# A change to a kernel

A Trainium2 kernel in raw Bass. Each change is traced through the code before it is run; then its result is given, and at the end why.

## The inputs

From the reference program:

~~~python
D_MODEL = 1024
BATCH = 1
SEQ = 512
DEPTH = 1
HEAD_DIM = 64
RWKV_HEADS = 8
RWKV_DIM = RWKV_HEADS * HEAD_DIM
LORA_W = 64
LORA_A = 64
LORA_G = 128
RWKV_COLS = 3 * RWKV_DIM + LORA_W + LORA_A + LORA_G
ATTN_PATTERNS = ((128, 1), (512, 4), (2048, 16))
ATTN_HEADS_PER_GROUP = 4
ATTN_HEADS = ATTN_HEADS_PER_GROUP * len(ATTN_PATTERNS)
ATTN_DIM = ATTN_HEADS * HEAD_DIM
ATTN_COLS = 3 * ATTN_DIM
ATTN_OUT_DIM = ATTN_HEADS_PER_GROUP * HEAD_DIM
ROT_DIM = HEAD_DIM // 4
ROPE_THETA = 500000.0
N_BRANCH = 2
IN_COLS = RWKV_COLS + ATTN_COLS + N_BRANCH * D_MODEL
MOE_GROUPS = 4
EXPERTS_PER_GROUP = 8
N_EXPERTS = MOE_GROUPS * EXPERTS_PER_GROUP
TOP_K_INNER = 2
D_EXPERT = D_MODEL // 2
MOE_BLOCK = 128
NORM_EPS = 1e-6
GN_EPS = 64e-5
DEPTH_2 = 2
CHUNK = 64
N_HEADS_A = 8
N_IDX_HEADS = 8
D_IDX = 64
TOPK_MAX = 256
Q_BLOCK = 128
N_HEADS_B = 8
N_PAST_CHUNKS = 8
BAND = (N_PAST_CHUNKS + 1) * CHUNK
REL_LO = -(CHUNK - 1)
REL_HI = 256
N_REL = REL_HI - REL_LO + 1
EPS = 1e-6
def setup_inputs(seed=0):
    out = dict(first_inputs(seed))
    for name, value in second_inputs(seed + 1).items():
        if name != "x":
            out[name + "_2"] = value
    return out
def setup_inputs(seed=0):
    import zlib
    import numpy as np
    out = dict(_drawn_inputs(seed))
    spreads = {}
    factors = {'gn_w': 2.832,
     'q_norm_g': 8.0,
     'k_norm_g': 8.0,
     'b_merge': 4.344,
     'b_router_group': 4.395,
     'b_router_expert': 3.527,
     'g_mix_2': 8.0,
     'b_in_2': 7.071,
     'qn_a_2': 8.0,
     'kn_a_2': 8.0,
     'qn_b_2': 8.0,
     'kn_b_2': 8.0,
     'rel_bias_2': 8.0,
     'g_ffn_2': 6.74}
    for name, (base, spread) in spreads.items():
        noise = np.random.default_rng([zlib.crc32(name.encode()), seed]).standard_normal(out[name].shape)
        drawn = base * np.exp(spread * noise) if base else spread * noise
        out[name] = jnp.asarray(drawn.astype(out[name].dtype))
    for name, factor in factors.items():
        out[name] = (out[name] * factor).astype(out[name].dtype)
    return out
~~~

## The kernel

This version passes the check below. Parts that the changes do not touch are left out, as marked.

~~~python
import itertools
from contextlib import ExitStack
import numpy as np
import concourse.bass as bass
from concourse import mybir
F32 = mybir.dt.float32
I32 = mybir.dt.int32
F32R = mybir.dt.float32r
BF16 = mybir.dt.bfloat16
ALU = mybir.AluOpType
ACT = mybir.ActivationFunctionType
AX = mybir.AxisListType.X
M, AD, SU, MX = ALU.mult, ALU.add, ALU.subtract, ALU.max
# ... lines 14 to 76 left out
    def up(self, name, *label, by=1):
        self.counts[name] = self.counts.get(name, 0) + by
        if label:
            self.also(name, *label)
        return self.handle(name), by
# ... lines 82 to 86 left out
    def at(self, *label):
        if not self.known:
            return None, 0
        name, value = self.known[label]
        return self.handle(name), value
    def now(self, name):
        return self.handle(name), self.counts.get(name, 0)
# ... lines 94 to 104 left out
class Engine:
    def __init__(self, e):
        self.e, self.seen = e, {}
    def wait_ge(self, sem, value):
        if value > 0 and self.seen.get(id(sem), 0) < value:
            self.seen[id(sem)] = value
            self.e.wait_ge(sem, value)
    def branch(self, flag):
        return self.e.If(self.e.value_load(flag, min_val=0, max_val=1024) > 0)
    def matmul(self, *a, **k):
        return self.e.matmul(*a, **k)
    def transpose(self, *a, **k):
        return self.e.transpose(*a, **k)
    def activation(self, *a, **k):
        return self.e.activation(*a, **k)
    def tensor_tensor(self, *a, **k):
        return self.e.tensor_tensor(*a, **k)
    def tensor_scalar(self, *a, **k):
        return self.e.tensor_scalar(*a, **k)
    def scalar_tensor_tensor(self, *a, **k):
        return self.e.scalar_tensor_tensor(*a, **k)
# ... lines 126 to 131 left out
    def tensor_copy(self, *a, **k):
        return self.e.tensor_copy(*a, **k)
# ... lines 134 to 157 left out
HP = [slice(0, 64), slice(64, 128)]
NW, NH = 4, 3
BASE = 16512
AT_CON, AT_COLB, AT_SMALL, AT_X, AT_H, AT_RING, AT_HALF, AT_FREE, TOP = (0, 1808, 2096, 2816, 6912, 15104, 19200, 25344,
                                                                       53200)
SIDE_BANKS = (4, 5, 6, 7)
GEMM_BANKS = (0, 1, 2, 3)
def program(nc, T, out):
    ctx = ExitStack()
    marks = Marks(nc, ctx)
    up, landed, also, at, now = marks.up, marks.landed, marks.also, marks.at, marks.now
    psum = ctx.enter_context(nc.psum_tensor("psum", [128, 8, 512], F32))
    def bank(i):
        return psum[:, i, :]
# ... lines 172 to 222 left out
    def tile_view(buf, n):
        w, nk, _ = tiles[n]
# ... lines 225 to 242 left out
    for L in range(2):
# ... lines 244 to 251 left out
        G_gate2.append(chunks_of(w2, [((3784, 2760)[n] + half * 512 + q * 256, 256) for half in range(2)
# ... lines 253 to 255 left out
        part = []
        for k0, chs in zip((0, 12), FF):
            ups = [(c0, w, [chunks_of(wgu, [(u * 2816 + c0, w)])[0] for u in range(2)]) for c0, w in chs]
            nk = sum(w for _, w in chs) // 128
            part.append((ups, nk, chunks_of(wdn[k0 * 128:(k0 + nk) * 128, :], HALVES)))
        G_ffn.append(part)
# ... lines 262 to 268 left out
    rk = Area(AT_FREE)
    US = rk("US", 14, 512)
    yH = [sb(f"yH{p}", AT_FREE + (8 + p) * 512, 512, dt=F32R) for p in range(4)]
    yL = [sb(f"yL{p}", AT_FREE + (4 + p) * 512, 512, dt=F32R) for p in range(4)]
    gup, Vn1, gnw, gnb = rk("gup", 512), rk("Vn1", 512), rk("gnw", 4, 64), rk("gnb", 4, 64)
    zr = Area(AT_RING + 3 * 1024, AT_HALF)
    Vn = [zr("Vn0", 512), Vn1]
    z_rope, z_ss, z_g = zr("z_rope", 3, 2 * 8 * 8), zr("z_ss", 4, 8), {who: zr(f"z_g{who}", 16) for who in ("q", "k")}
    Zst = sb("Zst", AT_HALF + 4096, 4, 512)
    bon, mean, var = rk("bon", 8), rk("mean", 8), rk("var", 8)
    AT_LATE = rk.lo
    lora, omka, om = rk("lora", 2, 512), rk("omka", 4), rk("om", 14)
# ... lines 281 to 318 stand in the diff
    v_rows = nc.dram_tensor("v_rows", [512, 768], F32).ap()
    qk_rows = nc.dram_tensor("qk_rows", [2, 6, 128, 512], F32).ap()
    gate_rows = nc.dram_tensor("gate_rows", [4, 4, 128, 512], F32).ap()
    qT, kT = sb("qT", AT_HALF + 2048, 6, 512), sb("kT", AT_H + 5120, 6, 512)
    toe = sb("toe", AT_H, 640)
    Vrow, Vmid, Vres = sb("Vrow", AT_H + 1024, 4, 256), sb("Vmid", AT_H + 2048, 3, 256), sb("Vres", AT_H + 3072, 4, 512)
# ... lines 325 to 340 left out
    e1, o1, o2, t32, inv = ex("e1", 4, 32), ex("o1", 4, 32), ex("o2", 4, 32), ex("t32", 4, 32), ex("inv", 4, 4)
# ... lines 342 to 394 left out
    MODULATION = [(m_in0, m_acc0, m_turn0, 512), (m_in1, m_acc1, m_turn1, 1024)]
    n4_xn, n4_ht = sb("n4_xn", AT_FREE, 4, 1024), sb("n4_ht", AT_FREE + 4096, 2, 512)
    TURN_BANKS, OUT_BANKS, GATE_BANKS = (4, 5), (6, 7), (2, 3)
    class Attention:
# ... lines 399 to 420 left out
        def end(self, u):
# ... lines 422 to 441 left out
    def attention1_order():
# ... lines 443 to 457 left out
        for t in range(20):
# ... lines 459 to 470 left out
            for step, *which in special.get(t, []):
                if step in ("joint", "permute", "spread"):
                    banks[step, *which] = turn_bank(),
                yield step, *which, *banks.get((step.removesuffix("_out"), *which), ())
    jobs = []
    for kind in ("b", "a"):
        for hp in range(4):
            for tb in range(4):
# ... lines 479 to 488 left out
                jobs.append(dict(pieces=[piece_], c=tb * 128, out=o, first=tb == 0, end=tb == 3, tb=tb, hp=hp,
                                 key=(kind, hp), acc=hp % 2))
    A2 = []
    for L in range(2):
        b2s = Area(at_scratch)
        A2.append(Attention(f"a2{L}", jobs, b2s, b2s, 512, 4, 3, 2, ((0, 1), (0, 1))))
    stage2 = [b2s(f"stage2{i}", 512) for i in range(2)]
    SLOT_PARTS = ((0, 2), (2, 16))
# ... lines 497 to 503 stand in the diff
        for n, (tag, ci, ch) in enumerate(WOVEN):
            for ti in range(len(ch.tiles)):
                for j in range(4):
                    yield [("gemm", n, ti, j)] + ([("spill", *full)] if full else [])
                    full = (n, j) if ti == len(ch.tiles) - 1 else None
# ... lines 509 to 514 left out
    EARLY = ("cum", "cl", "gain", "key", "kds", "Kt", "ka", "Bb", "Aa")
    def early_steps(pr):
# ... lines 517 to 520 left out
        for x in EARLY:
            for d in range(2):
                yield "early", pr, d, x
    def front_order():
        early = lambda *xs: [("early", 0, d, x) for x in xs for d in range(2)]
        after = {(0, 0): [],
                 (0, 1): [("U", 0), ("shift", 12), ("shift", 13)],
                 (1, 0): [("x",)],
                 (1, 1): [("tables",), ("lora", 0, 0, 0)],
                 (1, 2): [("lora", 0, 0, 1), ("early", 0, 0, "cum")],
                 (1, 3): [("U", 1), ("lora", 0, 1, 0), ("shift", 4), ("kk", 0, "squares")],
                 (2, 0): [("lora", 0, 1, 1), ("early", 0, 1, "cum"), ("kk", 0, "sums"), ("shift", 5)],
                 (2, 1): [("kk", 0, "root")] + early("cl") + [("shift", 6)],
                 (2, 2): [("kk", 0, "inverse")] + early("gain", "key") + [("shift", 7)],
# ... lines 535 to 541 stand in the diff
            for ti in range(len(ch.tiles)):
                yield "rkv", ci, ti
                yield from after[ci, ti]
    def recurrence_order():
        woven, events, sums = woven_steps(), [], []
        def more():
# ... lines 548 to 552 left out
            for x in next(woven, []):
                yield x
                if x[0] == "spill" and WOVEN[x[1]][0] in "qk":
                    assert not events
                    sums.append(x[1:])
        def event(bank_free):
            if events and (bank_free or events[0][0] != "turn"):
                yield events.pop(0)
        yield from front_order()
        for n in range(8):
            yield from more()
            if n == 3:
                yield "values", 0
        for pr in range(4):
            i0 = 5 if pr else 8
            if pr:
                yield "begin", pr
# ... lines 570 to 586 stand in the diff
                    yield from x
            else:
                for _ in range(2):
# ... lines 590 to 602 stand in the diff
                yield from event(False)
            for x in early:
                yield x
        assert not events and not sums
    BETWEEN = {**{1 + i: ("norming", 3, i) for i in range(9)}, 11: ("gated", 3), 12: ("gated_out", 3), 13: ("turned", 3),
               14: ("turned_out", 3)}
# ... lines 609 to 611 left out
    HEADS = {"qi": (Zq, 8, 1), "ki": (ks[:, :, 128:192], 1, 0), "ka": (ks[:, :, 0:64], 1, 0), "qa": (vb, 8, 2),
# ... lines 613 to 668 left out
    def tensor_program(pe):
        free = {b: [] for b in range(8)}
        def clear(b):
            for label in free[b]:
                pe.wait_ge(*at(*label))
# ... lines 674 to 678 left out
        def gemm_tile(tag, ci, ch, ti, banks, stay, pair, ready=None):
            _, k0, nk = ch.tiles[ti]
# ... lines 681 to 685 left out
        def gemm_rows(tag, ci, ch, ti, banks, pair, ready):
            n, k0, nk = ch.tiles[ti]
            H, L = tile_view(halfH[half_of[n]], n), tile_view(halfL[half_of[n]], n)
# ... lines 689 to 708 left out
        def gemm_bank(tag, ci, ch, ti, j, banks, stay, pair, ready=None):
            n, k0, nk = ch.tiles[ti]
            H, L = tile_view(halfH[half_of[n]], n), tile_view(halfL[half_of[n]], n)
# ... lines 712 to 792 left out
        def each(o, left, right):
            for c in range(8):
                cc = slice(c * 64, c * 64 + 64)
                for h in HP:
                    i = pe.matmul(o[h, cc], left[h, cc], right[h, cc], start=True, stop=True)
            return i
        def turned(o, x):
            for c in range(8):
                cc = slice(c * 64, c * 64 + 64)
                for h in HP:
                    i = pe.matmul(o[h, cc], x[h, cc], ist[h, :], start=True, stop=True)
            return i
        def rkv_tile(ci, ti):
            run(gemm_tile("rkv", ci, G_rkv[ci], ti, GEMM_BANKS, "weights", x_of, lambda k: ("n1", "L", k)))
        def rw_kk(pr, x):
            if x == "sums":
                pe.wait_ge(*at("masks"))
                pe.wait_ge(*at("kk2", pr))
                clear(Y_BANK)
                for t in range(4):
                    i = pe.matmul(bank(Y_BANK)[:, 2 * t:2 * t + 2], SL[0]["t1"][:, t * 128:(t + 1) * 128],
                                  K("blk")[:, 0:128:64], start=True, stop=True)
                i.then_inc(*up("rw_pe", "kk_sum", pr))
                free[Y_BANK] = [("kk_sqrt", pr)]
            if x == "spread":
                clear(Y_BANK)
                pe.wait_ge(*at("kk_inverse", pr))
                for t in range(4):
                    for h in range(2):
                        i = pe.matmul(bank(Y_BANK)[HP[h], t * 128:(t + 1) * 128],
                                      kk_n[:, t, h:h + 1].to_broadcast([128, 64]), ident, start=True, stop=True)
                i.then_inc(*up("rw_pe", "kk_spread", pr))
                free[Y_BANK] = [("kk_normed", pr)]
        def rw_lora(pr, d, n):
            b, h, name = ADA_BANK, HP[n], ("lw", "a")[n]
# ... lines 828 to 830 left out
            pe.matmul(bank(b), lora[h, d, pr * 128:(pr + 1) * 128], US[h, 12, :], start=True,
                      stop=True).then_inc(*up(f"rw_pe{d}", "pe", pr, d, name))
            free[b] = [("ev", pr, d, name)]
        def rw_values(pr):
            b = ADA_BANK
            clear(b)
            pe.wait_ge(*at("us", 8 + pr))
            turned(bank(b), US[:, 8 + pr, :]).then_inc(*up("rw_pe", "v_turned", pr))
# ... lines 839 to 856 stand in the diff
                clear(b)
# ... lines 858 to 871 stand in the diff
            b = CHAIN_BANKS[0][1]
            clear(b)
            pe.wait_ge(*at("rk2", pr))
            for c in range(8):
                for h in HP:
                    i = pe.matmul(bank(b)[h, c:c + 1], SL[0]["t1"][h, c * 64:c * 64 + 64], col("rk", pr)[h, :],
                                  start=True, stop=True)
            i.then_inc(*up("rw_pe", "bonus", pr))
            free[b] = [("bon", pr)]
# ... lines 881 to 918 stand in the diff
                i.then_inc(*up("rw_pe", "Y_done", pr))
                free[Y_BANK] = [("Y", pr)]
        def rw_gemm(n, ti, j):
            tag, ci, ch = WOVEN[n]
            gemm_bank(tag, ci, ch, ti, j, GEMM_BANKS, "weights" if tag == "g" else "tokens", x_of)
        def a1_turn(who, ci, j):
            turn(("a1", who, ci), Zst, j, Y_BANK, ("a1", who, ci, "rope"), [("a1", who, ci, "o", j)])
        def rw_gated(pr):
            b = CHAIN_BANKS[0][1]
            clear(b)
            for c in range(8):
                for h in range(2):
                    i = pe.matmul(bank(b)[HP[h], c * 64:c * 64 + 64], US[:, 13, c * 64:c * 64 + 64],
                                  gup[:, (2 * pr + h) * 64:(2 * pr + h) * 64 + 64], start=True, stop=True)
            i.then_inc(*up("rw_pe", "gate", pr))
            free[b] = [("Y_gated", pr)]
        def rw_turned(pr):
            b = CHAIN_BANKS[1][1]
            clear(b)
            pe.wait_ge(*at("Y_gated", pr))
            turned(bank(b), US[:, pr, :]).then_inc(*up("rw_pe", "y_turned", pr))
# ... lines 940 to 1171 left out
        def expert_up(j):
            u = j % 2
            pe.wait_ge(*at("XT", j, 1))
            for n in range(2):
# ... lines 1176 to 1178 left out
                for k in range(8):
                    for h in range(2):
                        W = wslot[(6 * j + 2 * n + h) % 8].rearrange("p (k n) -> p k n", k=8)
# ... lines 1182 to 1190 left out
        def expert_down(j):
# ... lines 1192 to 1209 left out
            for n in range(2):
                for k in range(4):
                    for h in range(2):
                        W = wslot[(6 * j + 4 + h) % 8].rearrange("p (k n) -> p k n", k=4)
# ... lines 1214 to 1260 left out
        def projection(L):
            tag, n_side = f"p{L}", 0
            ready = {"ki": "twice", "ka": "twice", "qi": "rope", "qa": "rope", "qb": "scale", "kb": "scale"}
            for step, *args in projection_order(L):
# ... lines 1265 to 1270 left out
                if step == "turn":
# ... lines 1272 to 1274 left out
                    Z = Zk if who in ("ki", "ka") else HEADS[who][0]
                    turn((tag, who), Z, j, b, (tag, who, ready[who]), [(tag, who, "o", j)])
                if step == "score":
                    tb, hp = args
                    bs, w = [SIDE_BANKS[(n_side + h) % 4] for h in range(2)], (tb + 1) * 128
# ... lines 1280 to 1356 left out
    def scalar_program(ac):
# ... lines 1358 to 1415 left out
        def raw_norm(tag, xn, ht, shift, spare, first, second, first_tile, last):
# ... lines 1417 to 1432 left out
            for k in range(8):
                ac.wait_ge(*at(tag, "ht", k))
                ac.activation(hH[:, k, :], ht[:, k % 2, :], IDENT, bias=shift(k)).then_inc(*up("norm_act", tag, "H", k))
# ... lines 1436 to 1441 left out
        def rw_kk(pr, x):
            if x == "root":
                ac.wait_ge(*at("kk_sum", pr))
                ac.activation(kk_n.rearrange("p t h -> p (t h)"), bank(Y_BANK)[:, 0:8], SQRT).then_inc(*up("rw_act", "kk_sqrt", pr))
        def rw_lora(pr, d, n):
            name = ("lw", "a")[n]
            ac.wait_ge(*at("pe", pr, d, name))
            ac.activation(SL[d][name], bank(ADA_BANK), SIG,
                          bias=col(("wd0", "ag0")[n], 4 * d + pr)).then_inc(*up(f"rw_act{d}", "ev", pr, d, name))
        def rw_values(pr):
# ... lines 1452 to 1456 left out
            ac.activation(Vn[pr % 2], bank(ADA_BANK), COPY).then_inc(*up("rw_act", "Vn", pr))
        def rw_early(pr, d, x):
            A, s = f"rw_act{d}", SL[d]
            if x == "cum":
                ac.wait_ge(*at("ev", pr, d, "cum"))
                ac.activation(s["e1"], s["cum"], EXP, scale=-DECAY).then_inc(*up(A, "ev", pr, d, "e1"))
                ac.activation(s["e3"], s["cum"], EXP, scale=DECAY).then_inc(*up(A, "ev", pr, d, "e3"))
            if x == "cl":
# ... lines 1465 to 1480 stand in the diff
                ac.wait_ge(*at("var_ms", pr))
                ac.activation(var, var, SQRT).then_inc(*up("rw_act", "var_root", pr))
        def rw_turned(pr):
            ac.wait_ge(*at("y_turned", pr))
            ac.activation(yH[pr], bank(CHAIN_BANKS[1][1]), COPY).then_inc(*up("rw_act", "yH", pr))
        spilled, turned_last = [0], [None]
# ... lines 1487 to 1515 left out
        def a1_ms(who, ci):
            ac.wait_ge(*at("a1", who, ci, "ms"))
            H = 8 - 4 * ci
            ac.activation(z_ss[:, :, 0:H], z_ss[:, :, 0:H], SQRT).then_inc(*up("hd_act", "a1", who, ci, "root"))
        def a1_turn(who, ci, j):
# ... lines 1521 to 1523 left out
            src = bank(Y_BANK)
            if 4 * ci + j >= 2:
                o, src = o.rearrange("p (r i) -> p r i", r=4), src.rearrange("p (i r) -> p r i", r=4)
# ... lines 1527 to 1550 left out
        def attention(A):
            for t in range(A.n + A.lag + 5):
                yield t
                if t < A.n and A.last(t):
# ... lines 1555 to 1558 left out
                    for h in range(2):
                        S = A.S[:, n % A.n_s, h, 0:A.width[n]]
# ... lines 1561 to 1563 left out
                if 0 <= u < A.n:
# ... lines 1565 to 1568 left out
                    if A.joint(u):
                        o = A.PT[:, u % A.n_p, :, 0:w]
                        src = bank(TURN_BANKS[u % 2])[:, 0:2 * w].rearrange("p (h x) -> p h x", h=2)
                    else:
                        o, src = A.PT[:, u % A.n_p, 0, 0:w], bank(TURN_BANKS[0])[:, 0:w]
                    ac.activation(o, src, COPY).then_inc(*up("at_act", A.tag, "pt", u, 0))
# ... lines 1575 to 1785 left out
    def vector_program(ve):
# ... lines 1787 to 1831 left out
        def raw_norm(tag, xn, ht, scale, shift, banks, first_tile, last, between=None):
# ... lines 1833 to 1919 left out
        def rw_kk(pr, x):
            t1 = SL[0]["t1"]
            if x == "squares":
                for d in range(2 if pr else 0):
                    ve.wait_ge(*at("ev", pr - 1, d, "Aa"))
                ve.wait_ge(*at("us", 4 + pr))
                ve.tensor_scalar(kk, US[:, 4 + pr, :], col("kk", pr), None, M).then_inc(*up(R_))
                ve.wait_ge(*now(R_))
                ve.tensor_tensor(t1, kk, kk, M).then_inc(*up(R_, "kk2", pr))
# ... lines 1929 to 1933 left out
            if x == "spread":
                ve.wait_ge(*at("kk_spread", pr))
                ve.tensor_tensor(kk, kk, bank(Y_BANK), M).then_inc(*up(R_, "kk_normed", pr))
        def rw_early(pr, d, x):
            D, s = f"rw_dve{d}", SL[d]
            ve.wait_ge(*now(D))
            if x == "cum":
                ve.wait_ge(*at("ev", pr, d, "lw"))
                if d == 0:
                    j = ve.tensor_tensor_scan(s["cum"], K("reset"), s["lw"], 0.0, M, AD)
                else:
                    j = ve.tensor_tensor_scan(s["cum"][:, ::-1], K("reset"), s["lw"][:, ::-1], 0.0, M, AD)
                j.then_inc(*up(D, "ev", pr, d, "cum"))
            elif x == "cl":
                ve.tensor_tensor(s["lw"], s["cum"], s["lw"], SU).then_inc(*up(D, "ev", pr, d, "cl"))
            elif x == "gain":
                ve.wait_ge(*at("ev", pr, d, "a"))
                ve.wait_ge(*now(R_))
                ve.tensor_scalar(s["t1"], s["a"], col("ka", pr), omka[:, pr:pr + 1], M, AD).then_inc(*up(D))
            elif x == "key":
                ve.tensor_tensor(s["t1"], s["t1"], US[:, 4 + pr, :], M).then_inc(*up(D))
            elif x == "kds":
                if d == 0:
                    ve.wait_ge(*now(R_))
                    ve.tensor_copy(kds, s["t1"]).then_inc(*up(D))
                else:
                    ve.wait_ge(*now("rw_dve0"))
                    ve.tensor_tensor(kds, kds, s["t1"], AD).then_inc(*up(D))
            elif x == "Kt":
                ve.wait_ge(*at("ev", pr, d, "e3"))
                ve.tensor_tensor(s["Kt"], s["t1"], s["e3"], M).then_inc(*up(D))
            elif x == "ka":
                ve.wait_ge(*now(R_))
                ve.tensor_tensor(s["t1"], kk, s["a"], M).then_inc(*up(D))
            elif x == "Bb":
# ... lines 1969 to 1975 stand in the diff
                ve.wait_ge(*at("Y_done", pr - 1))
            ve.wait_ge(*at("us", pr))
            for d in range(2):
                D, R, e1 = f"rw_dve{d}", G_[d]["R"], SL[d]["e1"]
                ve.wait_ge(*at("ev", pr, d, "e1"))
                ve.tensor_copy(ends[d], e1[:, 63:512:64] if d == 0 else e1[:, 0:512:64]).then_inc(*up(D))
                ve.tensor_tensor(R, US[:, pr, :], e1, M).then_inc(*up(D, "ev", pr, d, "R"))
        def rw_prep(pr, d, i):
# ... lines 1984 to 1990 stand in the diff
                if name == "Dt":
                    ve.tensor_tensor(by_chunk(s["Lt"]), by_chunk(b), repeat_rows(K(("OU", "OL")[d]), 8),
                                     M).then_inc(*up(D, "ev", pr, d, "Lt"))
            elif i == 13:
                ve.wait_ge(*now(D))
                ve.tensor_tensor(by_chunk(s["R0"]), by_chunk(s["Dt"]), repeat_rows(ist, 8),
                                 AD).then_inc(*up(D, "ev", pr, d, "R0"))
            elif i >= 14:
# ... lines 1999 to 2011 stand in the diff
                    ve.tensor_tensor(s["t1"], US[:, pr, :], kds, M).then_inc(*up(R_, "rk2", pr))
        def rw_bonus(pr):
            ve.wait_ge(*at("bonus", pr))
            ve.tensor_copy(bon, bank(CHAIN_BANKS[0][1])[:, 0:8]).then_inc(*up(R_, "bon", pr))
        def rw_loop(pr, d, s, part):
# ... lines 2017 to 2036 stand in the diff
                if s:
                    ve.scalar_tensor_tensor(out=Sn, in0=bn, scalar=end, in1=sp_[d], op0=M,
                                            op1=AD).then_inc(*up(D, "S", pr, d, s))
                else:
                    ve.tensor_scalar(Sn, bn, end, None, M).then_inc(*up(D, "S", pr, d, s))
        def rw_norming(pr, i):
            Y, t3 = US[:, pr, :], US[:, 4 + pr, :]
            Yc, tc = by_chunk(Y), by_chunk(t3)
            ve.wait_ge(*now(R_))
            if i == 0:
                ve.wait_ge(*at("Y_done", pr))
                ve.tensor_copy(Y, bank(Y_BANK)).then_inc(*up(R_, "Y", pr))
            elif i == 1:
# ... lines 2050 to 2052 left out
            elif i == 2:
                ve.tensor_tensor(Yc, Yc, repeat_cols(mean, 64), SU).then_inc(*up(R_))
            elif i == 3:
                ve.tensor_tensor(t3, Y, Y, M).then_inc(*up(R_))
            elif i == 4:
# ... lines 2058 to 2060 left out
                ve.tensor_tensor(tc, by_chunk(Vn[pr % 2]), repeat_cols(bon, 64), M).then_inc(*up(R_, "t3", pr))
            elif i == 5:
# ... lines 2063 to 2070 left out
            elif i == 8:
                ve.tensor_tensor(Y, Y, t3, AD).then_inc(*up(R_, "Y_sum", pr))
        def rw_gated(pr):
            ve.wait_ge(*at("gate", pr))
            ve.wait_ge(*at("Y_sum", pr))
            ve.tensor_tensor(US[:, pr, :], US[:, pr, :], bank(CHAIN_BANKS[0][1]), M).then_inc(*up(R_, "Y_gated", pr))
        def rw_turned(pr):
            ve.wait_ge(*at("yH", pr))
            ve.tensor_tensor(yL[pr], bank(CHAIN_BANKS[1][1]), yH[pr].bitcast(F32), SU).then_inc(*up(R_, "yL", pr))
# ... lines 2080 to 2084 left out
        def a1_sum(who, ci, t):
            Z, H = a1_z(ci)
# ... lines 2087 to 2089 left out
        def a1_ms(who, ci):
            Z, H = a1_z(ci)
            ve.wait_ge(*now(H_))
            ve.tensor_scalar(z_ss[:, :, 0:H], z_ss[:, :, 0:H], 1.0 / 64, EPS, M, AD).then_inc(*up(H_, "a1", who, ci, "ms"))
        def a1_scale(who, ci, t):
            Z, H = a1_z(ci)
# ... lines 2096 to 2101 left out
        def a1_gain(who, ci):
            ve.wait_ge(*at("gqk_in"))
            Z, H = a1_z(ci)
            gained(Z, H, z_g[who])
        def a1_rope_(who, ci, half):
            for n in range(2):
                ve.wait_ge(*at("t1", "sin", n))
            Z, H = a1_z(ci)
# ... lines 2110 to 2138 left out
        def rope(tag, who, Z, H, tmp, half=None):
# ... lines 2140 to 2142 left out
            t1, t2 = z[:, :, :, 0:8], z[:, :, :, 8:16]
            co, si = (x[:, ts, :].unsqueeze(2).to_broadcast([128, nt, H, 8]) for x in (cs, sn))
            ve.wait_ge(*now(H_))
            ve.tensor_tensor(a, t1, co, M).then_inc(*up(H_))
# ... lines 2147 to 2149 left out
            ve.tensor_tensor(t1, t1, si, M).then_inc(*up(H_))
            ve.wait_ge(*now(H_))
            ve.tensor_tensor(t2, c, t1, AD).then_inc(*up(H_))
            ve.wait_ge(*now(H_))
            ve.tensor_tensor(t1, a, b, SU).then_inc(*up(H_, *((tag, who, "rope") if half != 0 else ())))
# ... lines 2155 to 2262 left out
        def route():
            ve.tensor_scalar(ix4, K("iota", 0, 4), -1.0, 4.0, M, AD).then_inc(*up(O_))
            ve.tensor_copy(sums16[:, 0, :], K("before")).then_inc(*up(O_))
# ... lines 2266 to 2286 left out
            for t in range(4):
                ve.max(top8[:, t, :], e1[:, t, :]).then_inc(*up(O_))
# ... lines 2289 to 2291 left out
            for t in range(4):
                ve.match_replace(o2[:, t, :], find[:, t, :], e1[:, t, :], SENT).then_inc(*up(O_))
# ... lines 2294 to 2324 left out
        def shares():
            ve.memset(find[:, :, 1:2], -SENT).then_inc(*up(O_))
            ve.wait_ge(*now(O_))
            for t in range(4):
                ve.match_replace(o1[:, t, :], find[:, t, :], e1[:, t, :], SENT).then_inc(*up(O_))
# ... lines 2330 to 2352 left out
            left, rest = over, (o1, o2)
            for c in range(3):
                ve.wait_ge(*now(O_))
                ve.tensor_copy(share[:, c, :], left.rearrange("p a b -> p (a b)")).then_inc(*up(O_, *(("share",) * (c == 2))))
                if c < 2:
# ... lines 2358 to 2360 left out
                    left = rest[c]
# ... lines 2362 to 2369 left out
        def slot_shares():
# ... lines 2371 to 2374 left out
            for h in range(2):
                ve.tensor_copy(gslot[HP[h], :], shared[HP[h], :, h]).then_inc(*up(O_, *(("gslot",) * h)))
# ... lines 2377 to 2472 left out
        def projection(L):
            tag, n_side, n_r, D = f"p{L}", 0, 0, H_
            for step, *args in projection_order(L):
                who = args[0] if args else None
                Z, H, _ = HEADS.get(who, (None, None, None))
# ... lines 2478 to 2690 left out
    def pool_program(po):
# ... lines 2692 to 2699 left out
        for h in range(2):
            for buf, src in ((gnw, "gnw"), (gnb, "gnb")):
                row = T[src][h:h + 1, :].to_broadcast([64, 256]).rearrange("p (a b) -> p a b", a=4)
                po.dma_start(buf[HP[h], :, :], row).then_inc(*landed("lora"))
        also("lora", "lora_in")
        po.dma_start(t_pi, T["pos1"]).then_inc(*landed("pos1", "t1", "pos_in"))
        po.wait_ge(*at("lsplit", FIRST_WOVEN - 1))
        for who, src in (("q", "q_norm_g"), ("k", "k_norm_g")):
            po.dma_start(z_g[who], T[src][:, 0:16].to_broadcast([128, 16])).then_inc(*landed("gqk"))
        also("gqk", "gqk_in")
        def modulation(L, n):
            m_in, _, _, w = MODULATION[L]
# ... lines 2712 to 2726 left out
        po.wait_ge(*at("Y_done", 3))
# ... lines 2728 to 2797 left out
    def sync_program(sp):
        def load(n):
# ... lines 2800 to 2803 left out
            for src, o in pieces:
                dst = tile_view(ring[r], n)[:, :, o:o + src.shape[-1]]
                sp.dma_start(dst, src.rearrange("(k p) n -> p k n", p=128)).then_inc(*landed(f"ring{r}"))
            also(f"ring{r}", "tile_in", n)
        def expert_tile(i):
            j, part, h = i // 6, i % 6 // 2, i % 2
            src = T[("w_gate", "w_up", "w_down")[part]][0, 2 * j + h]
            nk = (8, 8, 4)[part]
            dst, src = wslot[i % 8].rearrange("p (k n) -> p k n", k=nk), src.rearrange("(p k) n -> p k n", p=128)
            if i in (8, 9):
                sp.wait_ge(*at("gate_half"))
                sp.dma_start(dst[:, 0:4, :], src[:, 0:4, :]).then_inc(*landed(f"wslot{i % 8}"))
# ... lines 2816 to 2821 left out
            sp.dma_start(dst, src).then_inc(*landed(f"wslot{i % 8}", "expert_in", i))
        def second_halves():
            sp.wait_ge(*at("gu", 0, 0))
            for i in (8, 9):
                dst = wslot[i % 8].rearrange("p (k n) -> p k n", k=8)
                src = T["w_up"][0, i - 6].rearrange("(p k) n -> p k n", p=128)
                sp.dma_start(dst[:, 4:8, :], src[:, 4:8, :]).then_inc(*landed(f"wslot{i % 8}", "expert_in", i))
# ... lines 2829 to 2894 left out
    with ctx:
        block = ctx.enter_context(nc.Block())
        @block.tensor
        def _(e):
            tensor_program(Engine(e))
        @block.vector
        def _(e):
            vector_program(Engine(e))
        @block.scalar
        def _(e):
            scalar_program(Engine(e))
        @block.gpsimd
        def _(e):
            pool_program(Engine(e))
        @block.sync
        def _(e):
            sync_program(Engine(e))
def kernel(**inputs):
# ... lines 2913 to 2947 left out
    T = {k: nc.dram_tensor(f"in_{k}", x.shape, mybir.dt.from_np(x.dtype), kind="ExternalInput").ap()
# ... lines 2949 to 2953 left out
~~~

## The check

Each version is built for the chip and then run in the instruction-level simulator with its race detector on. The run must end, and the outputs must be finite and agree with the reference within bounds. A version can fail by a data race, a semaphore race, a deadlock, NaN or inf, wrong values, a read of memory that it has not written, or a refusal by the build. The simulator fills memory that was never written with NaN and refuses most reads of bytes that still belong to an earlier tile.

## Change 1, to the kernel above

~~~diff
--- before.py
+++ after.py
@@ -281,38 +281,40 @@
     rk.lo += -rk.lo % 16
     U = sb("U", rk.lo, 14, 514)
     n1_xn = sb("n1_xn", 44000, 4, 1024)
-    OUTS = ("R", "W1T", "U1", "Mrb", "Mrk", "Bn", "Kn")
+    OUTS = ("R", "H", "Mrb", "Mrk", "Bn", "Kn")
     G_ = [{}, {}]
-    for n, d in [("R", 0), ("W1T", 0), ("Bn", 1), ("Mrb", 0), ("Mrk", 0), ("Bn", 0), ("Kn", 0),
-                 ("R", 1), ("W1T", 1), ("U1", 1), ("Mrb", 1), ("Mrk", 1), ("U1", 0), ("Kn", 1)]:
+    for n, d in [("R", 0), ("Ab", 0), ("Bn", 1), ("Mrb", 0), ("Mrk", 0), ("Bn", 0), ("Kn", 0),
+                 ("R", 1), ("Ab", 1), ("H", 1), ("Mrb", 1), ("Mrk", 1), ("H", 0), ("Kn", 1)]:
         G_[d][n] = rk(f"{n}{d}", 512)
     ends = [rk(f"ends{d}", 8) for d in range(2)]
     kk_n = rk("kk_n", 4, 2)
     st = [rk(f"st{d}", 2, 64) for d in range(2)]
     sp_ = [rk(f"sp{d}", 64) for d in range(2)]
     SA = [rk(f"SA{d}", 64) for d in range(2)]
+    Wt = [rk(f"Wt{d}", 64) for d in range(2)]
     m_in0, m_acc0, m_turn0 = [rk(f"m_in0{i}", 512) for i in range(2)], rk("m_acc0", 512), rk("m_turn0", 512)
     stage = [rk(f"stage{i}", 512) for i in range(2)]
     spare = [rk(f"slot{i}", 512) for i in range(14)] + [sb(f"slot{14 + i}", AT_X + 512 * i, 512) for i in range(8)]
     kk, kds = spare[20], spare[21]
-    SL = []
+    SL, AB = [], []
     for d in range(2):
         s = spare[10 * d:10 * d + 10]
-        SL.append(dict(lw=s[0], cum=s[1], a=s[2], e3=s[3], t1=s[4], Aa=s[5], Bb=s[6], Kt=s[7], An=s[8], e1=s[9],
-                       MakT=s[0], Dm=s[1], Dt=s[2], Lt=s[3], R0=s[4], D2=s[5], Dt2=s[6], D4=s[7], R1=s[9],
-                       QT=s[2], GT=s[6], H=s[1], KV=s[5]))
+        SL.append(dict(lw=s[0], cum=s[1], a=s[2], e3=s[3], t1=s[4], Bb=s[6], Kt=s[7], MakT=s[8], e1=s[9],
+                       Dm=s[1], Dt=s[2], Lt=s[3], R0=s[4], Dt2=s[6], D4=s[7], R1=s[9], QT=s[2], GT=s[6]))
+        AB.append((s[5], G_[d]["Ab"]))
     PRODS = [("Dt2", "Dm", "Dt", None, "Dt"), ("D2", "Dt", "Dm", None, "Dt"), ("R0a", "D2", "R0", "R0", "D2"),
              ("D4", "Dt2", "D2", None, "D2"), ("R1a", "D4", "R0", "R0", "D4"), ("R1b", "D4", "R1", "R0", "R1a"),
              ("R1c", "D4", "R1", "R0", "R1b"), ("QT", "R1", None, None, "R1c"), ("GT", "Lt", "QT", None, "QT"),
-             ("Ha", "GT", "R1", "R1", "GT"), ("Hb", "GT", "H", "R1", "Ha"), ("KV", "MakT", "Vn", None, "GT"),
-             ("Hc", "GT", "H", "R1", "Hb"), ("U1", "H", "KV", None, "Hc"), ("W1T", "An", "H", None, "Hc")]
-    BY_ACT = ("Dt2", "D2", "D4", "QT", "GT", "KV", "U1", "W1T")
+             ("Ha", "GT", "R1", "R1", "GT"), ("Hb", "GT", "H", "R1", "Ha"), ("Hc", "GT", "H", "R1", "Hb")]
+    BY_ACT = ("Dt2", "D2", "D4", "QT", "GT")
     INTO = {"R0a": "R0", "R1a": "R1", "R1b": "R1", "R1c": "R1", "Ha": "H", "Hb": "H", "Hc": "H"}
     MASKS = [("MakT", "Kt", "Aa", ("US", "LS")), ("Mrb", "Bb", "R", ("UI", "LI")), ("Mrk", "Kt", "R", ("UI", "LI")),
              ("Dm", "Aa", "Bb", ("DL", "DU")), ("Dt", "Bb", "Aa", ("DU", "DL"))]
     CHAIN_BANKS = ((4, 4), (5, 5))
     Y_BANK, ADA_BANK = 6, 7
-    def piece(d, name):
+    def piece(pr, d, name):
+        if name in ("Aa", "D2"):
+            return AB[d][(pr + (name == "D2")) % 2]
         return G_[d][name] if name in OUTS else SL[d][name]
     oH = [sb(f"oH{n}", AT_FREE + n * 512, 512, dt=F32R) for n in range(2)]
     oL = [sb(f"oL{n}", AT_FREE + 1024 + n * 512, 512, dt=F32R) for n in range(2)]
@@ -497,7 +499,7 @@
     TURN = {"qi": (qiT, None), "ki": (kiT, None), "ka": (kaT, 1), "qa": (qaT, 0), "qb": (qbT, 2), "kb": (kbT, 3)}
     def gain_of(L, g):
         return None if g is None else col(f"gab{L}", g) if g % 2 else g8[:, 1 + 2 * L + g // 2:2 + 2 * L + g // 2]
-    TURNS = [("An", "Aa"), ("Bn", "Bb"), ("Kn", "Kt")]
+    TURNS = [("Bn", "Bb"), ("Kn", "Kt")]
     N_PREP = 14 + len(PRODS)
     def woven_steps():
         full = None
@@ -535,7 +537,7 @@
                  (2, 3): [("kk", 0, "spread")] + early("kds") + [("U", 2), ("shift", 0)] + early("Kt"),
                  (3, 0): early("ka", "Bb", "Aa"),
                  (3, 1): [("begin", 0), ("shift", 1), ("shift", 2)],
-                 (3, 2): [("prep", 0, d, i) for i in (5, 6) for d in range(2)] + [("shift", 3)],
+                 (3, 2): [("prep", 0, d, 6) for d in range(2)] + [("shift", 3)],
                  (3, 3): [("prep", 0, d, 7) for d in range(2)] + [("U", 3)] +
                          [("shift", j) for j in (8, 9, 10, 11)]}
         for ci, ch in enumerate(G_rkv):
@@ -570,17 +572,18 @@
             for i in range(i0, N_PREP):
                 for d in range(2):
                     yield "prep", pr, d, i
-                if (i - 4) * 19 // 24 > (i - 5) * 19 // 24:
+                if (i - 4) * 19 // 21 > (i - 5) * 19 // 21:
                     yield from more()
                 if pr < 3 and i < i0 + 5:
                     yield "kk", pr + 1, ("squares", "sums", "root", "inverse", "spread")[i - i0]
                 if pr and 5 <= i < 14:
                     yield "norming", pr - 1, i - 5
-                if pr and i in (25, 27):
-                    yield ("gated", "turned")[(i - 25) // 2], pr - 1
-                for _ in range(2 if not pr and i in (16, 20, 24) else 1):
+                if pr and i in (21, 23):
+                    yield ("gated", "turned")[(i - 21) // 2], pr - 1
+                for _ in range(2 if i in ((16, 20, 24), (6, 8, 10, 12))[pr > 0] else 1):
                     yield "ada",
-                yield from event(i > 8)
+                for _ in range(1 + (i % 4 == 0)):
+                    yield from event(i > 8)
             yield "bonus", pr
             if pr == 3:
                 for x in woven:
@@ -590,13 +593,13 @@
                     yield from more()
             early = early_steps(pr + 1) if pr < 3 else iter([])
             for s in range(8):
-                for part in range(2):
+                for part in range(3):
                     for d in range(2):
                         yield "loop", pr, d, s, part
-                        x = next(early, None)
+                        x = next(early, None) if part != 1 else None
                         if x:
                             yield x
-                    if pr < 3:
+                    if pr < 3 and part != 1:
                         yield from more()
                 if pr == 3 and s in (2, 4):
                     yield ("mods", "mods_out")[s // 2 - 1],
@@ -839,18 +842,18 @@
             free[b] = [("Vn", pr)]
         def rw_prep(pr, d, i):
             b = CHAIN_BANKS[d][i % 2]
-            if 5 <= i < 8:
-                name, src = TURNS[i - 5]
+            if 6 <= i < 8:
+                name, src = TURNS[i - 6]
                 clear(b)
                 pe.wait_ge(*at("ev", pr, d, "Aa"))
-                turned(bank(b), piece(d, src)).then_inc(*up(f"rw_pe{d}", "pe", pr, d, name))
+                turned(bank(b), piece(pr, d, src)).then_inc(*up(f"rw_pe{d}", "pe", pr, d, name))
                 free[b] = [("ev", pr, d, name)]
             elif 8 <= i < 13:
                 name, left, right, _ = MASKS[i - 8]
                 clear(b)
                 if right == "R":
                     pe.wait_ge(*at("ev", pr, d, "R"))
-                each(bank(b), piece(d, left), piece(d, right)).then_inc(*up(f"rw_pe{d}", "pe", pr, d, name))
+                each(bank(b), piece(pr, d, left), piece(pr, d, right)).then_inc(*up(f"rw_pe{d}", "pe", pr, d, name))
                 free[b] = [("ev", pr, d, "Lt" if name == "Dt" else name)]
             elif i >= 14:
                 name, left, right, _, after = PRODS[i - 14]
@@ -858,14 +861,10 @@
                 pe.wait_ge(*at("ev", pr, d, after))
                 if name == "R0a":
                     pe.wait_ge(*at("ev", pr, d, "R0"))
-                if name == "KV":
-                    pe.wait_ge(*at("Vn", pr))
-                if name == "W1T":
-                    pe.wait_ge(*at("ev", pr, d, "An"))
                 if right is None:
-                    j = turned(bank(b), piece(d, left))
+                    j = turned(bank(b), piece(pr, d, left))
                 else:
-                    j = each(bank(b), piece(d, left), Vn[pr % 2] if right == "Vn" else piece(d, right))
+                    j = each(bank(b), piece(pr, d, left), piece(pr, d, right))
                 j.then_inc(*up(f"rw_pe{d}", "pe", pr, d, name))
                 free[b] = [("ev", pr, d, name)]
         def rw_bonus(pr):
@@ -881,38 +880,48 @@
         def rw_loop(pr, d, s, part):
             g = G_[d]
             c, cc = chunk_at(d, s)
-            Sc = st[d][:, s % 2, :]
-            bs, bn = CHAIN_BANKS[d]
-            Y = bank(Y_BANK)
+            Sc, b, Y, Aa = st[d][:, s % 2, :], CHAIN_BANKS[d][0], bank(Y_BANK), piece(pr, d, "Aa")
+            bw, ba, bn = (bank(b)[:, 64 * n:64 * n + 64] for n in range(3))
             if part == 0:
                 if s:
-                    clear(bs)
-                    pe.wait_ge(*at("S", pr, d, s - 1))
-                    for h in HP:
-                        i = pe.matmul(bank(bs)[h, 0:64], g["W1T"][h, cc], Sc[h, :], start=True, stop=True)
-                    i.then_inc(*up(f"rw_pe{d}", "wS", pr, d, s))
-                    free[bs] = [("SA", pr, d, s)]
+                    pe.wait_ge(*at("W", pr, d, s - 1))
                 else:
-                    pe.wait_ge(*at("ev", pr, d, "W1T"))
+                    clear(b)
+                    pe.wait_ge(*at("Vn", pr))
+                    pe.wait_ge(*at("ev", pr, d, "MakT"))
                     pe.wait_ge(*at("ev", pr, d, "Kn"))
                     if d == 0:
                         clear(Y_BANK)
+                for h in HP:
+                    i = pe.matmul(bw[h, :], SL[d]["MakT"][h, cc], Vn[pr % 2][h, cc], start=True, stop=s == 0)
+                if s:
+                    pe.wait_ge(*at("S", pr, d, s - 1))
+                    for h in HP:
+                        i = pe.matmul(bw[h, :], Aa[h, cc], Sc[h, :], start=False, stop=True)
+                i.then_inc(*up(f"rw_pe{d}", "wS", pr, d, s))
                 for h in HP:
                     pe.matmul(Y[h, cc], g["Mrk"][h, cc], Vn[pr % 2][h, cc], start=s == 0 and d == 0, stop=False,
                               skip_group_check=True)
                     if s:
                         pe.matmul(Y[h, cc], g["R"][h, cc], Sc[h, :], start=False, stop=False, skip_group_check=True)
                 return
-            if s < 7:
-                clear(bn)
+            if part == 1:
+                if not s:
+                    pe.wait_ge(*at("ev", pr, d, "Hc"))
+                pe.wait_ge(*at("W", pr, d, s))
                 for h in HP:
-                    pe.matmul(bank(bn)[h, 0:64], g["Kn"][h, cc], Vn[pr % 2][h, cc], start=True, stop=False)
+                    i = pe.matmul(ba[h, :], g["H"][h, cc], Wt[d][h, :], start=True, stop=True)
+                i.then_inc(*up(f"rw_pe{d}", "HW", pr, d, s))
+                if s < 7:
+                    for h in HP:
+                        pe.matmul(bn[h, :], g["Kn"][h, cc], Vn[pr % 2][h, cc], start=True, stop=False)
+                return
             pe.wait_ge(*at("SA", pr, d, s))
+            free[b] = [("SA", pr, d, s)]
             if s < 7:
                 for h in HP:
-                    i = pe.matmul(bank(bn)[h, 0:64], g["Bn"][h, cc], SA[d][h, :], start=False, stop=True)
+                    i = pe.matmul(bn[h, :], g["Bn"][h, cc], SA[d][h, :], start=False, stop=True)
                 i.then_inc(*up(f"rw_pe{d}", "dS", pr, d, s))
-                free[bn] = [("S", pr, d, s)]
             for h in HP:
                 i = pe.matmul(Y[h, cc], g["Mrb"][h, cc], SA[d][h, :], start=False, stop=True, skip_group_check=True)
             if s == 7 and d == 1:
@@ -1465,16 +1474,16 @@
                 ac.wait_ge(*at("ev", pr, d, "cl"))
                 ac.activation(s["lw"], s["lw"], EXP, scale=-DECAY).then_inc(*up(A, "ev", pr, d, "elw"))
         def rw_prep(pr, d, i):
-            if 5 <= i < 8:
-                name = TURNS[i - 5][0]
+            if 6 <= i < 8:
+                name = TURNS[i - 6][0]
                 ac.wait_ge(*at("us", 2))
                 ac.wait_ge(*at("pe", pr, d, name))
-                ac.activation(piece(d, name), bank(CHAIN_BANKS[d][i % 2]),
+                ac.activation(piece(pr, d, name), bank(CHAIN_BANKS[d][i % 2]),
                               COPY).then_inc(*up(f"rw_act{d}", "ev", pr, d, name))
             elif i >= 14 and PRODS[i - 14][0] in BY_ACT:
                 name = PRODS[i - 14][0]
                 ac.wait_ge(*at("pe", pr, d, name))
-                ac.activation(piece(d, name), bank(CHAIN_BANKS[d][i % 2]),
+                ac.activation(piece(pr, d, name), bank(CHAIN_BANKS[d][i % 2]),
                               COPY).then_inc(*up(f"rw_act{d}", "ev", pr, d, name))
         def rw_norming(pr, i):
             if i == 4:
@@ -1969,7 +1978,7 @@
                 ve.tensor_tensor(s["Bb"], s["t1"], s["e3"], M).then_inc(*up(D))
             else:
                 ve.wait_ge(*at("ev", pr, d, "elw"))
-                ve.scalar_tensor_tensor(out=s["Aa"], in0=kk, scalar=-1.0, in1=s["lw"], op0=M,
+                ve.scalar_tensor_tensor(out=piece(pr, d, "Aa"), in0=kk, scalar=-1.0, in1=s["lw"], op0=M,
                                         op1=M).then_inc(*up(D, "ev", pr, d, "Aa"))
         def rw_begin(pr):
             if pr:
@@ -1984,7 +1993,7 @@
             D, s, b = f"rw_dve{d}", SL[d], bank(CHAIN_BANKS[d][i % 2])
             if 8 <= i < 13:
                 name, _, _, mask = MASKS[i - 8]
-                o = piece(d, name)
+                o = piece(pr, d, name)
                 ve.wait_ge(*at("pe", pr, d, name))
                 ve.tensor_tensor(by_chunk(o), by_chunk(b), repeat_rows(K(mask[d]), 8),
                                  M).then_inc(*up(D, "ev", pr, d, name))
@@ -1999,13 +2008,13 @@
                 name, _, _, add, _ = PRODS[i - 14]
                 if name in BY_ACT:
                     return
-                o = piece(d, INTO.get(name, name))
+                o = piece(pr, d, INTO.get(name, name))
                 ve.wait_ge(*at("pe", pr, d, name))
                 if add is None:
                     ve.tensor_copy(o, b).then_inc(*up(D, "ev", pr, d, name))
                 else:
                     ve.wait_ge(*now(D))
-                    ve.tensor_tensor(o, b, piece(d, add), AD).then_inc(*up(D, "ev", pr, d, name))
+                    ve.tensor_tensor(o, b, piece(pr, d, add), AD).then_inc(*up(D, "ev", pr, d, name))
                 if (name, d) == ("R1c", 0):
                     ve.wait_ge(*now(D))
                     ve.wait_ge(*now("rw_dve1"))
@@ -2017,20 +2026,16 @@
             D = f"rw_dve{d}"
             c, cc = chunk_at(d, s)
             Sc, Sn, end = st[d][:, s % 2, :], st[d][:, (s + 1) % 2, :], ends[d][:, c:c + 1]
-            bs, bn = (bank(b)[:, 0:64] for b in CHAIN_BANKS[d])
+            bw, ba, bn = (bank(CHAIN_BANKS[d][0])[:, 64 * n:64 * n + 64] for n in range(3))
             if part == 0:
-                if s:
-                    ve.wait_ge(*at("wS", pr, d, s))
-                    ve.tensor_tensor(SA[d], bs, G_[d]["U1"][:, cc], AD).then_inc(*up(D, "SA", pr, d, s))
-                    if s < 7:
-                        ve.wait_ge(*at("S", pr, d, s - 1))
-                        ve.tensor_scalar(sp_[d], Sc, end, None, M).then_inc(*up(D))
-                else:
-                    ve.wait_ge(*now(D))
-                    ve.wait_ge(*at("ev", pr, d, "U1"))
-                    if pr:
-                        ve.wait_ge(*at("Y_done", pr - 1))
-                    ve.tensor_copy(SA[d], G_[d]["U1"][:, cc]).then_inc(*up(D, "SA", pr, d, s))
+                ve.wait_ge(*at("wS", pr, d, s))
+                ve.tensor_copy(Wt[d], bw).then_inc(*up(D, "W", pr, d, s))
+                if 0 < s < 7:
+                    ve.wait_ge(*at("S", pr, d, s - 1))
+                    ve.tensor_scalar(sp_[d], Sc, end, None, M).then_inc(*up(D))
+            elif part == 1:
+                ve.wait_ge(*at("HW", pr, d, s))
+                ve.tensor_copy(SA[d], ba).then_inc(*up(D, "SA", pr, d, s))
             elif s < 7:
                 ve.wait_ge(*at("dS", pr, d, s))
                 ve.wait_ge(*now(D))
~~~

### Trace

1. Hunks in order.
 - Buffers: `W1T`, `U1` leave `G_` for `Ab`, `H`; `Wt` (2×64 words) is new. `MakT` moves to `s[8]`, `H` leaves `s[1]`, and `Aa`/`D2` alternate in `AB[d]` by `pr`.
 - `PRODS` loses KV, U1, W1T; `TURNS` loses An.
 - Front order drops prep 5; the recurrence order is rescaled for `N_PREP` 26, and the loop gets three parts.
 - Tensor `rw_prep`: index shift and `piece(pr, …)`. Tensor `rw_loop`: `bw`, `ba`, `bn` are columns 0, 64, 128 of `CHAIN_BANKS[d][0]`, with labels wS, W, HW, SA, dS, S.
 - Scalar and vector prep: the same renames. Vector `rw_loop`: copies to `Wt` and `SA`, then the state update.

2. Space, in words. `AT_FREE` is 25344. US 7168, gup and Vn1 1024, gnw and gnb 512, three 8s, lora 1024, omka 4, om 14 give 35114, rounded to 35120. `G_` has 14 pieces, 7168, giving 42288. ends 16, kk_n 8, st 256, sp_ 128, SA 128 and Wt 128 give 42952. m_in0 ends at 43976, m_acc0 at 44488, m_turn0 at 45000, stage at 46024, and 14 slots at 53192. `TOP` is 53200, so eight words (32 bytes) remain. `n1_xn` starts at 44000, and m_in0 still ends below it. Slots 0 to 4 overlapped it before and still do.

3. Does `U` (14×514 words from 35120) lie under an early write? `Ab0` sits at offset 512 over U0 and U1. At pr=0, `Aa` is `AB[d][0]`, that is `s[5]`, and `D2` is `Ab`, first written at i=15, after every shift in the front order. `Bn1` at offset 1024 covers U1 and U2; shifts 1 and 2 come at (3,1), and `ac.wait_ge(*at("us", 2))` stays. `H` is written still later, at Ha. This closes.

4. Lifetimes. `Aa` must now last through its loop. At pr=0 it is `s[5]`, while early steps write pr=1's `Aa` into `Ab`, where pr=0's D2 was last read by the D4 product. At pr=1, D2 returns to `s[5]` at i=15, behind PE's last loop read. `MakT` in `s[8]` is written at i=8 and is in no early step's output. `H` left `s[1]`, which early `cum` overwrites. No reader is lost.

5. Values. The old SA was W1T^T S + U1, with W1T = An^T H, An = Aa^T per chunk, and U1 = H^T KV. The new `bw` is MakT^T V + Aa^T S, and `ba` is H^T `Wt`. These agree. At s=0 there is no S term, and `stop=s == 0` fits.

6. Schedule counts. "ada": the old total is 24 + 3·24 = 96. The new one is 18+3 = 21 for pr=0 and 21+4 = 25 for each later pair, so 96. "more" in prep: 19−2 = 17 for pr=0 and 19 otherwise, both before and after. Loop "more" and early slots skip part 1, so two per s remain. Event chances for pr=0 are 18+5 = 23 against 21, and 26 against 24 later. Norming 5 to 13 and gated/turned at 21 and 23 all fall below 26.

7. SBUF order in the loop. `Wt` is rewritten after `wS`(s+1), which follows `HW`(s) on PE. `SA` is rewritten after `HW`(s+1), which follows its last Mrb read. `sp_` is rewritten after the wait on S(s-1). The slot S(s) writes is Sc of s-1, whose PE reads precede `dS`(s). Of these, `Wt`, `SA` and the slot are ordered because matmuls complete in program order, as the Trainium skill's TensorE page states. The dropped `Y_done` wait on SA is covered by `HW`.

8. PSUM bits. `start=True` clears the bank over the written quadrants. In part 0 both halves start, then both accumulate, with no other start between them in that bank. In part 1 `ba` starts and finishes before `bn` starts; `bn` accumulates in part 2. Woven GEMMs use banks 0 to 3, lora bank 7, Y bank 6. Accumulation is sound.

9. Do two engines meet in bank 4 (d=0)? First trip, s=0: `clear(b)`, then `bw` with `wS`=0's increment; DVE copies `bw`; PE waits `W`(0) before `ba`. That pair is ordered. Next, PE ends `ba` with `HW`, and DVE runs `ve.tensor_copy(SA[d], ba)` after waiting only on `HW`. PE's next instructions are `pe.matmul(bn[h, :], g["Kn"][h, cc], Vn[pr % 2][h, cc], start=True, stop=False)`. Does anything hold them until SA is done? The wait `pe.wait_ge(*at("SA", pr, d, s))` stands in part 2, after them. Nothing orders the DVE read of columns 64–127 against the PE write of columns 128–191 of the same bank and quadrants.

10. Did the removed lines supply that order? Old part 1 called `clear(bn)`; `CHAIN_BANKS` gave `bs` and `bn` the same bank, and `free[bs] = [("SA", pr, d, s)]`. PE therefore waited for the DVE read before the Kn product. That `clear(bn)` is gone.

11. Middle trip, s=3. Part 0 waits `W`(2), then issues `MakT` into `bw`; `S`(2) is waited only before the Aa product. DVE may still be reading `bn` for S(2) in that bank. Previously `clear(bs)` waited S before any write. This is a second unordered pair. Bytes are disjoint in both cases. The Trainium skill's PSUM page says a TensorE write and a VectorE read of one bank and quadrant at once collide, disjoint columns included, and that the guard must be by bank and quadrant. d=1 repeats both in bank 5.

12. Last trip, s=7: no `bn` product, so only the MakT overlap with S(6) remains. `free[b]` is then SA(7), so the next pair's prep is ordered.

13. Weighing. Space, lifetimes, algebra and counts hold. The first fault met is PE's Kn write beside DVE's copy of `ba` at s=0, in every pair and direction, since `HW` releases both at once; the MakT write beside the S update follows at s=1. The remaining doubt is whether a bank-level overlap on disjoint columns is reported. The forecast is a PSUM bank conflict.

Verdict before the run: it fails with a data race (chance of passing: 27 in 100).

### Result

The version failed with a data race.

~~~text
PsumBankConflict: PSUM bank conflict (core 0): DVE READ(psum) and the earlier PE WRITE(psum) both use PSUM bank 4, partitions 0-31, and nothing orders them: the earlier instruction is PE instruction #1225 and engine DVE is only synchronized with PE instructions through #1224.
Prior Instruction I-1674 :  PE Matmult out=[dt.float32@psum_set+2176:[[4096, 64], [1, 64]]] in=[dt.float32@Vn0_97_set:[[512, 64], [1, 64]], dt.float32@Kn0_117_set:[[512, 64], [1, 64]]] start_tensor_calc=True stop_tensor_calc=False tile_size=(64, 64) tile_position=(0, 0) 
Current Instruction I-20280 : DVE TensorCopy wait:S[rw_pe0]>=24 out=[dt.float32@SA0_132_set:[[64, 128], [1, 64]]] in=[dt.float32@psum_set+2112:[[4096, 128], [1, 64]]]  update:S[rw_dve0]++1
~~~

## Trying a fix

Steps 9 and 11 found this. Conflicting: PE's `Kn0` product, #1225, writes bank 4 at offset 2176; DVE's `SA0` copy reads 2112, synchronized only through #1224. The repair can hold `Kn` until `SA`, and the next `MakT` until `S`.

~~~diff
--- before.py
+++ after.py
@@ -885,5 +885,5 @@
             if part == 0:
                 if s:
-                    pe.wait_ge(*at("W", pr, d, s - 1))
+                    pe.wait_ge(*at("S", pr, d, s - 1))
                 else:
                     clear(b)
@@ -913,11 +913,10 @@
                     i = pe.matmul(ba[h, :], g["H"][h, cc], Wt[d][h, :], start=True, stop=True)
                 i.then_inc(*up(f"rw_pe{d}", "HW", pr, d, s))
-                if s < 7:
-                    for h in HP:
-                        pe.matmul(bn[h, :], g["Kn"][h, cc], Vn[pr % 2][h, cc], start=True, stop=False)
                 return
             pe.wait_ge(*at("SA", pr, d, s))
             free[b] = [("SA", pr, d, s)]
             if s < 7:
+                for h in HP:
+                    pe.matmul(bn[h, :], g["Kn"][h, cc], Vn[pr % 2][h, cc], start=True, stop=False)
                 for h in HP:
                     i = pe.matmul(bn[h, :], g["Bn"][h, cc], SA[d][h, :], start=False, stop=True)
~~~

In each chain bank every PE write now follows the DVE read before it: `ba` waits `W`, `Kn` waits `SA`, and the next `MakT` waits `S`. The `Kn` and `Bn` products become adjacent, so no other start clears their bits. Counts and space are unchanged, and `S` depends on no later PE work, so no cycle is added. The remaining risk is a fault in the rearranged schedule or the left-out lines that the first conflict hid; a pass is more likely. Chance of passing: 79 in 100.

The patched version passed the check.

The run confirms that the reported conflict is gone and that none other shows; it was not run on a chip. The patch cures the fault: PE writes `Kn` only after the `SA` copy, and `MakT` after the `S` update. It gives up the overlap of `Kn` with the copy and of `MakT` with that update. The `MakT` hunk was not tested alone. The later `S` wait in part 0 is now redundant.

## Why change 1 failed

The rule is in the message, and the Trainium skill's PSUM page states it too: a TensorE write and a VectorE read in one bank and quadrant at once collide even at disjoint columns.

Before the change, `clear(bn)` held the Kn product behind the `SA` read only for s>0; at s=0 `SA` came from `U1` in SBUF. `clear(bs)` held the next write behind `S`.

A chip overlapping the two would raise an error and mostly read wrong data.

The trace in hindsight. The trace's forecast was right. Step 9 decided it. Step 6 is false at "early slots skip part 1, so two per s remain": `more` keeps two per s, the early slots four (two parts, two directions). Step 10's "PE therefore waited for the DVE read before the Kn product" holds only for s>0. Step 13's "since `HW` releases both at once" is false: the Kn product does not wait for `HW`. The space, ada, more and event counts recompute. The result settles the doubt about disjoint columns. Step 11's second pair was not reported; the patched version removes it with the `S` wait. No deciding step rested on left-out lines.

To carry over. When a change packs several loop results into one PSUM bank and drops a bank-clearing wait, check that each TensorE write to that bank is ordered with every VectorE or ScalarE access to the same bank and quadrant, whatever the columns. A semaphore on one matmul does not cover the matmuls issued after it.
